# A change to a kernel

A Trainium2 kernel in Tile. Each change is traced through the code before it is run; then its result is given, and at the end why.

## The inputs

From the reference program:

~~~python
D_MODEL = 1024
BATCH = 1
SEQ = 256
DEPTH = 2
N_A = (DEPTH + 1) // 2
N_B = DEPTH // 2
HEAD_DIM = 64
A_GROUPS = 3
A_HEADS_PER_GROUP = 5
A_HEADS = A_GROUPS * A_HEADS_PER_GROUP
A_WIDTH = A_HEADS * HEAD_DIM
DILATED_PATTERNS = ((128, 1), (512, 4), (2048, 16))
QUERY_BLOCK = 128
ROT_DIM = HEAD_DIM // 4
ROPE_THETA = 500000.0
NEG_INF = -1e30
CHUNK = 128
GMLP_HALF = 2 * D_MODEL
GMLP_GROUPS = 8
N_EXPERT_GROUPS = 4
EXPERTS_PER_GROUP = 4
N_EXPERTS = N_EXPERT_GROUPS * EXPERTS_PER_GROUP
TOP_K_INNER = 2
D_EXPERT = 256
EPS = 1e-6
kernel_name = "hybrid_dilated_attn_gmlp_hmoe_encoder"
_drawn_inputs = setup_inputs
def setup_inputs(seed: int = 0) -> dict:
    key = jax.random.key(seed)
    ks = jax.random.split(key, 24)
    f32 = jnp.float32
    def nrm(k, shape, fan_in, s=1.0):
        return jax.random.normal(k, shape, f32) * (s * fan_in ** -0.5)
    def gain(k, shape):
        return 1.0 + 0.02 * jax.random.normal(k, shape, f32)
    D = D_MODEL
    return {
        "x": jax.random.normal(ks[0], (BATCH, SEQ, D), f32),
        "c": jax.random.normal(ks[1], (BATCH, D), f32),
        "norm_mix": gain(ks[2], (DEPTH, D)),
        "norm_ffn": gain(ks[3], (DEPTH, D)),
        "w_ada": nrm(ks[4], (DEPTH, D, 6 * D), D, 0.5),
        "b_ada": 0.01 * jax.random.normal(ks[5], (DEPTH, 6 * D), f32),
        "a_w_qkv": nrm(ks[6], (N_A, D, 3 * A_WIDTH), D),
        "a_w_o": nrm(ks[7], (N_A, A_WIDTH, D), A_WIDTH),
        "b_w_in": nrm(ks[8], (N_B, D, 2 * GMLP_HALF), D),
        "b_v_gain": gain(ks[9], (N_B, GMLP_HALF)),
        "b_w_s": nrm(ks[10], (N_B, GMLP_GROUPS, CHUNK, CHUNK), CHUNK),
        "b_b_s": 1.0 + 0.01 * jax.random.normal(ks[11], (N_B, GMLP_GROUPS, CHUNK), f32),
        "b_w_o": nrm(ks[12], (N_B, GMLP_HALF, D), GMLP_HALF),
        "r_w_group": nrm(ks[13], (DEPTH, D, N_EXPERT_GROUPS), D),
        "r_b_group": 0.01 * jax.random.normal(ks[14], (DEPTH, N_EXPERT_GROUPS), f32),
        "r_w_expert": nrm(ks[15], (DEPTH, N_EXPERT_GROUPS, D, EXPERTS_PER_GROUP), D),
        "r_b_expert": 0.01 * jax.random.normal(ks[16], (DEPTH, N_EXPERT_GROUPS, EXPERTS_PER_GROUP), f32),
        "e_w_gate": nrm(ks[17], (DEPTH, N_EXPERTS, D, D_EXPERT), D),
        "e_w_up": nrm(ks[18], (DEPTH, N_EXPERTS, D, D_EXPERT), D),
        "e_w_down": nrm(ks[19], (DEPTH, N_EXPERTS, D_EXPERT, D), D_EXPERT),
        "final_norm": gain(ks[20], (D,)),
    }
def setup_inputs(seed=0):
    import zlib
    import numpy as np
    out = dict(_drawn_inputs(seed))
    spreads = {}
    factors = {'norm_mix': 4.728,
     'norm_ffn': 3.771,
     'b_ada': 2.864,
     'b_v_gain': 8.0,
     'b_b_s': 8.0,
     'r_b_group': 5.013,
     'r_b_expert': 8.0,
     'final_norm': 2.951}
    for name, (base, spread) in spreads.items():
        noise = np.random.default_rng([zlib.crc32(name.encode()), seed]).standard_normal(out[name].shape)
        drawn = base * np.exp(spread * noise) if base else spread * noise
        out[name] = __import__('jax').numpy.asarray(drawn.astype(out[name].dtype))
    for name, factor in factors.items():
        out[name] = (out[name] * factor).astype(out[name].dtype)
    return out
~~~

## The kernel

This version passes the check below. Parts that the changes do not touch are left out, as marked.

~~~python
from contextlib import ExitStack
import concourse.bass as bass
import concourse.tile as tile
from concourse import mybir
from concourse._compat import with_exitstack
F32 = mybir.dt.float32
F32R = mybir.dt.float32r
BF16 = mybir.dt.bfloat16
I32 = mybir.dt.int32
U32 = mybir.dt.uint32
AF = mybir.ActivationFunctionType
OP = mybir.AluOpType
AX = mybir.AxisListType
PSUM = bass.MemoryType.PSUM
P = 128
D = 1024
T = 256
DC = D // P
NB = T // P
NH = 15
HD = 64
NE = 16
CAP = 64
NEG = -1e30
EPS = 1e-6
POS = (0, 2, 1)
W8, W4, K1 = 16, 8, 10
C_ID, C_TRI, C_IOTA, C_I4, C_COS, C_SIN, C_FOLD, C_N = 0, 128, 256, 320, 324, 340, 356, 388
K_B, K_NORM, K_VG, K_N = 0, 96, 128, 144
@with_exitstack
def encoder(ctx: ExitStack, tc: tile.TileContext, a: dict, out: bass.AP, dbg=None):
    nc = tc.nc
    ctx.enter_context(tc.manual_schedule())
    const = ctx.enter_context(tc.tile_pool(name="const", bufs=1))
    w8 = ctx.enter_context(tc.tile_pool(name="w8", bufs=W8))
    w4 = ctx.enter_context(tc.tile_pool(name="w4", bufs=W4))
    k1 = ctx.enter_context(tc.tile_pool(name="k1", bufs=K1))
    sm = ctx.enter_context(tc.tile_pool(name="sm", bufs=3))
    ps = ctx.enter_context(tc.tile_pool(name="ps", bufs=1, space=PSUM))
    def big(name, shape=(P, 2048), dt=F32):
        return w8.tile(list(shape), dt, name=name, tag="w8")
    def mid(name, shape=(P, D), dt=F32):
        return w4.tile(list(shape), dt, name=name, tag="w4")
    def small(name, shape=(P, T), dt=F32):
        return k1.tile(list(shape), dt, name=name, tag="k1")
    def warm(n):
        p = bank("warm")
        for _ in range(n):
            mm(p, zeros[:, 0:P], zeros, start=True, stop=True)
    def load(name, src, shape=(P, 2048)):
        t = big(name, shape)
        nc.sync.dma_start(t, src)
        return t
    def bank(name, shape=(P, 512)):
        return ps.tile(list(shape), F32, name=name, tag="b", bufs=4)
    def bank2(name, shape=(P, 1024)):
        return ps.tile(list(shape), F32, name=name, tag="s", bufs=2)
    mm = nc.tensor.matmul
    V, S, G = nc.vector, nc.scalar, nc.gpsimd
    def rows(src, n):
        return bass.AP(tensor=src.tensor, offset=src.offset, ap=[[0, P], [1, n]])
    X = [const.tile([P, D], F32, name=f"X{b}") for b in range(NB)]
    cact = const.tile([P, D], F32, name="cact")
    cst = const.tile([P, C_N], F32, name="cst")
# ... lines 65 to 68 left out
    cols = const.tile([P, K_N], F32, name="cols")
    nc.scalar.dma_start(cols, a["cols"])
    bp1 = const.tile([P, 96], F32, name="bp1")
    wr = const.tile([P, 2, DC, 32], F32, name="wr")
    rb = const.tile([P, 40], F32, name="rb")
    ident = cst[:, C_ID:C_ID + P]
    iota = cst[:, C_IOTA:C_IOTA + CAP]
    iota4 = cst[:, C_I4:C_I4 + 4]
    junk = const.tile([P, D], BF16, name="junk")
    nhalf = const.tile([P, 1], F32, name="nhalf")
    G.memset(nhalf, -0.5)
    tri = const.tile([P, P], BF16, name="tri")
    G.tensor_copy(tri, cst[:, C_TRI:C_TRI + P])
    ones = const.tile([P, P], BF16, name="ones")
    G.memset(ones, 1.0)
    zeros = const.tile([P, 512], BF16, name="zeros")
    G.memset(zeros, 0.0)
    LG = const.tile([P, NB, 8], F32, name="LG")
    G.memset(LG, NEG)
    LS = const.tile([P, NB, 8], F32, name="LS")
    G.memset(LS, NEG)
    modc = [const.tile([P, 48], F32, name=f"modc{l}") for l in range(2)]
    GS = {}
    ada_next = [0]
    gt = {}
    def ada_cols(l, i):
        if i < 8:
            return (i, 8 + i)
        if i < 12:
            return (16 + 2 * (i - 8), 17 + 2 * (i - 8))
        if i < 20:
            return (24 + i - 12, 32 + i - 12)
        return (40 + 2 * (i - 20), 41 + 2 * (i - 20))
    def gains(l, f, j0, j1):
        if (l, f) not in GS:
            GS[l, f] = (const.tile([P, DC], F32, name=f"G{l}{f}"), const.tile([P, DC], F32, name=f"B{l}{f}"))
        g, b = GS[l, f]
        sh, sc = (24, 32) if f else (0, 8)
        kb = K_B + 48 * l
        kn = K_NORM + 16 * l + 8 * f
        for j in [slice(j0, j1)]:
            o = lambda base: slice(base + j0, base + j1)
            V.tensor_tensor(g[:, j], modc[l][:, o(sc)], bp1[:, o(48 * l + sc)], op=OP.add)
            V.tensor_tensor(g[:, j], g[:, j], cols[:, o(kn)], op=OP.mult)
            V.tensor_tensor(b[:, j], modc[l][:, o(sh)], cols[:, o(kb + sh)], op=OP.add)
    def row_gate(l, f):
        c0 = 40 if f else 16
        col = sm.tile([P, DC], F32, name="gcol")
        V.tensor_tensor(col, modc[l][:, c0:c0 + 8], cols[:, K_B + 48 * l + c0:K_B + 48 * l + c0 + 8], op=OP.add)
        g = const.tile([P, D], F32, name=f"gt{l}{f}", tag="gt", bufs=2)
        for h in range(2):
            p = bank("pgt", (P, 4, P))
            for j in range(4):
                nc.tensor.transpose(p[:, j, :], col[:, 4 * h + j:4 * h + j + 1].to_broadcast([P, P]), ident)
            S.activation(g[:, h * 512:(h + 1) * 512], p.rearrange("p a b -> p (a b)"), AF.Copy)
        gt[l, f] = g
    def ada(n):
        for _ in range(n):
            if ada_next[0] >= 48:
                return
            l, i = divmod(ada_next[0], 24)
            ada_next[0] += 1
            ada_tile(l, i, load("wada", a["w_ada"][l, i]))
            if i == 7 and l > 0:
                gains(l, 0, 0, 8)
            elif i == 19:
                gains(l, 1, 0, 8)
    def ada_tile(l, i, w):
        for h, c in enumerate(ada_cols(l, i)):
            V.scalar_tensor_tensor(junk, w[:, h * D:(h + 1) * D], 1.0, cact, op0=OP.mult, op1=OP.mult,
                                   accum_out=modc[l][:, c:c + 1])
    def rstd_of(src, b):
        ss = sm.tile([P, 2], F32, name="ss")
        S.activation(junk, src, AF.Square, scale=1.0 / 32.0, accum_out=ss[:, 0:1])
        V.tensor_scalar_add(ss[:, 1:2], ss[:, 0:1], EPS)
        r = sm.tile([P, 1], F32, name="rstd")
        G.tensor_tensor(r, ss[:, 1:2], nhalf, op=OP.pow)
        return r
    def transpose_rows(xn, b, evac):
        for h in range(2):
            p = bank("ptr", (P, 4, P))
            for j in range(4):
                nc.tensor.transpose(p[:, j, :], xn[:, (4 * h + j) * P:(4 * h + j + 1) * P], ident)
            evac(b, h, p)
    def split(w, n, eng, m=P):
        hi, lo = mid("whi", dt=F32R), mid("wlo", dt=F32R)
        S.activation(hi[:m, :n], w, AF.Copy)
        eng.tensor_tensor(lo[:m, :n], w, hi[:m, :n].bitcast(F32), op=OP.subtract)
        return hi, lo
    def residual(y, g, b):
        t = mid("rt")
        for n in range(2):
            sl = slice(n * 512, (n + 1) * 512)
            V.tensor_tensor(t[:, sl], y[:, sl], g[:, sl], op=OP.mult)
            (V if n else G).tensor_tensor(X[b][:, sl], X[b][:, sl], t[:, sl], op=OP.add)
    RT = {}
    def router_prep(l):
        g, bb = GS[l, 1]
        wg = const.tile([P, DC, 32], F32, name="wg", tag="wg", bufs=1)
        V.tensor_tensor(wg, wr[:, l], g[:, :, None].to_broadcast([P, DC, 32]), op=OP.mult)
        p = bank("plb", (P, 20))
        for k in range(DC):
            mm(p, bb[:, k:k + 1].to_broadcast([P, P]), wr[:, l, k, 0:20], start=(k == 0), stop=(k == 7))
        lb = sm.tile([P, 20], F32, name="lb", bufs=1)
        V.tensor_tensor(lb, p, rb[:, 20 * l:20 * l + 20], op=OP.add)
        RT[l] = (wg, lb)
    def three(x, w):
        return ((x[0], w[0]), (x[0], w[1]), (x[1], w[0]))
    def attention():
# ... lines 178 to 183 left out
        def evac(b, h, p):
            o = xnT[:, 4 * h:4 * h + 4, b * P:(b + 1) * P]
            if h:
                V.tensor_copy(o, p)
            else:
                S.activation(o, p, AF.Copy)
# ... lines 190 to 195 left out
        def acc(b, n):
            return pq[b, n][:, :480] if n < 2 else pk[b][:, (n - 2) * 512:(n - 2) * 512 + 480]
        def project(o, j, w):
            for b in range(NB):
                for i, (x_, w_) in enumerate(three(hx, w)):
                    for n in range(2):
                        mm(o(b, n), x_[:, j, b * P:(b + 1) * P], w_[:, n * 480:(n + 1) * 480],
                           start=(j == 0 and i == 0), stop=(j == 7 and i == 2))
# ... lines 204 to 219 left out
        QK = [big("QK", (P, 30, HD)) for b in range(NB)]
# ... lines 221 to 229 left out
        VV = big("VV", (P, NB, 960))
        QT = [big("QT", (P, 8, T)) for _ in range(2)]
        def rope(b):
            r1, r2 = QK[b][:, :, 0:8], QK[b][:, :, 8:16]
            cos = cst[:, None, C_COS + 8 * b:C_COS + 8 * b + 8].to_broadcast([P, 30, 8])
            sin = cst[:, None, C_SIN + 8 * b:C_SIN + 8 * b + 8].to_broadcast([P, 30, 8])
            t = mid("rope", (P, 4, 30, 8))
            V.tensor_tensor(t[:, 0], r1, cos, op=OP.mult)
            V.tensor_tensor(t[:, 1], r2, sin, op=OP.mult)
            V.tensor_tensor(t[:, 2], r2, cos, op=OP.mult)
            V.tensor_tensor(t[:, 3], r1, sin, op=OP.mult)
            V.tensor_tensor(r1, t[:, 0], t[:, 1], op=OP.subtract)
            V.tensor_tensor(r2, t[:, 2], t[:, 3], op=OP.add)
        def turn_qk(b, u):
            p = bank2("pT", (P, 8, P))
            for c in range(8):
                w = P if c < 7 else HD
                src = QK[b].rearrange("p h d -> p (h d)")[:, u * 960 + c * P:u * 960 + c * P + w]
                nc.tensor.transpose(p[:w, c, :], src, ident)
            sl = slice(b * P, (b + 1) * P)
            S.activation(QT[u][:, 0:7, sl], p[:, 0:7, :], AF.Copy)
            V.tensor_copy(QT[u][:HD, 7, sl], p[:HD, 7, :])
# ... lines 252 to 275 left out
        def score(s):
            h, qb = divmod(s, 2)
            p = bank2("pS")
            for g in range(3):
                i = 3 * h + g
                r = slice((i % 2) * HD, (i % 2) * HD + HD)
                mm(p[:, POS[g] * T:(POS[g] + 1) * T], QT[0][r, i // 2, qb * P:(qb + 1) * P], QT[1][r, i // 2, :],
                   start=True, stop=True)
            return p
        def soften(s, p):
            e = mid("prob", (P, 768))
            mn = sm.tile([P, 1], F32, name="mn")
            V.tensor_tensor_reduce(e, p[:, :768], mask[:, s % 2, :], -0.125, -NEG, OP.add, OP.min, mn)
            tot[s] = sm.tile([P, 1], F32, name="tot")
            S.activation(e, e, AF.Exp, bias=mn, scale=-1.0, accum_out=tot[s])
            prob[s] = e
        def normalise(s):
            ri = sm.tile([P, 1], F32, name="ri")
            V.reciprocal(ri, tot.pop(s))
            V.tensor_scalar_mul(prob[s], prob[s], ri)
        def turn(s):
            h, qb = divmod(s, 2)
            if qb == 0:
                PT[h] = big("PT", (P, 6, T))
            e = prob.pop(s)
            for u in range(2):
                p = bank("pP", (P, 3, P))
                for c in range(3):
                    k = (3 * u + c) * P
                    nc.tensor.transpose(p[:, c, :], e[:, k:k + P], ident)
                S.activation(PT[h][:, 3 * u:3 * u + 3, qb * P:(qb + 1) * P], p, AF.Copy)
# ... lines 307 to 321 left out
        def load_wo(i):
            if i < 3:
                wo[i] = load("wo", a["w_o"][2 * i * P:(2 * i + 2) * P, :].rearrange("(k p) d -> p k d", p=P), (P, 2, D))
            else:
                wo[i] = big("wo", (P, 2, D))
                nc.sync.dma_start(wo[i][:, 0, :], a["w_o"][6 * P:7 * P, :])
                nc.sync.dma_start(wo[i][:HD, 1, :], a["w_o"][7 * P:7 * P + HD, :])
        def split_wo(c):
            m = P if c < 7 else HD
            return split(wo[c // 2][:m, c % 2, :], D, G, m)
# ... lines 332 to 362 left out
        for b in range(NB):
            for c in (6, 7):
                proj_out(y, b, ox, ws[c], c, P if c < 7 else HD, False, c == 7)
            residual(y[b], gt[0, 0], b)
    def proj_out(y, b, x, w, c, m, first, last):
        for i, (x_, w_) in enumerate(three(x, w)):
            for n in range(2):
                mm(y[b][:, n * 512:(n + 1) * 512], x_[:m, c, b * P:(b + 1) * P], w_[:m, n * 512:(n + 1) * 512],
                   start=(first and i == 0), stop=(last and i == 2))
    def gating():
        g, bb = GS[1, 0]
        hx = (big("hhi", (P, DC, T), F32R), big("hlo", (P, DC, T), F32R))
        rs = [rstd_of(X[b], b) for b in range(NB)]
        xn = [mid("xn") for b in range(NB)]
        for b in range(NB):
            V.tensor_scalar_mul(xn[b], X[b], rs[b])
        def evac(b, h, p):
            t = mid("hk", (P, 4, P))
            for j in range(4):
                k = 4 * h + j
                if j % 2:
                    S.activation(t[:, j, :], p[:, j, :], AF.Identity, bias=bb[:, k:k + 1], scale=g[:, k:k + 1])
                else:
                    V.tensor_scalar(t[:, j, :], p[:, j, :], g[:, k:k + 1], bb[:, k:k + 1],
                                    op0=OP.mult, op1=OP.add)
            o = hx[0][:, 4 * h:4 * h + 4, b * P:(b + 1) * P]
            S.activation(o, t, AF.Copy)
            V.tensor_tensor(hx[1][:, 4 * h:4 * h + 4, b * P:(b + 1) * P], t, o.bitcast(F32), op=OP.subtract)
        for b in range(NB):
            transpose_rows(xn[b], b, evac)
        win, ws = {}, {}
        def fetch(i):
            if i < 32:
                t = i // 2
                if i % 2 == 0:
                    win[t] = load("win", a["w_in"][t])
                ws[i] = split(win[t][:, (i % 2) * D:(i % 2 + 1) * D], D, G)
                if i % 2:
                    del win[t]
        wo, wos = {}, {}
        def fetch_o(c):
            if c < 16:
                if c % 2 == 0:
                    wo[c // 2] = load("bwo", a["b_wo"][c // 2], (P, 2, D))
                wos[c] = split(wo[c // 2][:, c % 2, :], D, G)
        vv = [big("vv") for b in range(NB)]
        st = [sm.tile([P, 4, 6], F32, name="bst") for b in range(NB)]
        fetch(0)
        fetch(1)
        for n in range(4):
            pv = [bank("pvv") for b in range(NB)]
            for q in range(4):
                i = 4 * n + q
                fetch(i + 2)
                w = ws.pop(i)
                for b in range(NB):
                    for k in range(2):
                        kc = 2 * q + k
                        for u, (x_, w_) in enumerate(three(hx, w)):
                            mm(pv[b], x_[:, kc, b * P:(b + 1) * P], w_[:, k * 512:(k + 1) * 512],
                               start=(kc == 0 and u == 0), stop=(kc == 7 and u == 2))
            for b in range(NB):
                S.activation(vv[b][:, n * 512:(n + 1) * 512], pv[b], AF.Gelu)
                V.bn_stats(st[b][:, n, :], vv[b][:, n * 512:(n + 1) * 512])
            ada(2)
        for b in range(NB):
            mv = sm.tile([P, 2], F32, name="bmv")
            V.bn_aggr(mv, st[b].rearrange("p a b -> p (a b)"))
            r = sm.tile([P, 2], F32, name="lrs")
            V.tensor_scalar_add(r[:, 0:1], mv[:, 1:2], EPS)
            G.tensor_tensor(r[:, 1:2], r[:, 0:1], nhalf, op=OP.pow)
            V.tensor_scalar(vv[b], vv[b], mv[:, 0:1], r[:, 1:2], op0=OP.subtract, op1=OP.mult)
        wb = big("wb", (P, 2, 8, P))
        wsb, bsb = wb[:, 0], wb[:, 1]
        nc.sync.dma_start(wsb, a["w_s"])
        nc.sync.dma_start(bsb, rows(a["b_s"], D))
        gx = ([big("ghi", (P, 8, T), F32R) for _ in range(2)], [big("glo", (P, 8, T), F32R) for _ in range(2)])
        uT = {}
        def gate_chunk(c):
            p = bank("pvs", (P, T))
            for b in range(NB):
                mm(p[:, b * P:(b + 1) * P], vv[b][:, c * P:(c + 1) * P], wsb[:, c // 2, :], start=True, stop=True)
            t = small("gch", (P, NB, P))
            V.scalar_tensor_tensor(t, p.rearrange("p (b q) -> p b q", b=NB), cols[:, K_VG + c:K_VG + c + 1],
                                   bsb[:, c // 2:c // 2 + 1, :].to_broadcast([P, NB, P]), op0=OP.mult, op1=OP.add)
            tf = t.rearrange("p b q -> p (b q)")
            V.tensor_tensor(tf, tf, uT[c // 4][:, c % 4, :], op=OP.mult)
            hi = gx[0][c // 8][:, c % 8, :]
            S.activation(hi, tf, AF.Copy)
            V.tensor_tensor(gx[1][c // 8][:, c % 8, :], tf, hi.bitcast(F32), op=OP.subtract)
        for n in range(4):
            pu = [bank("pu", (P, 2, T)) for _ in range(2)]
            for q in range(4):
                i = 16 + 4 * n + q
# ... lines 457 to 460 left out
                for k in range(2):
                    kc = 2 * q + k
                    for f in range(4):
                        for u, (x_, w_) in enumerate(three(hx, w)):
                            mm(pu[f // 2][:, f % 2, :], w_[:, k * 512 + f * P:k * 512 + (f + 1) * P], x_[:, kc, :],
                               start=(kc == 0 and u == 0 and f % 2 == 0), stop=(kc == 7 and u == 2),
                               skip_group_check=True)
                if n > 0:
                    gate_chunk(4 * (n - 1) + q)
            uT[n] = mid("uT", (P, 4, T))
            for u in range(2):
                S.activation(uT[n][:, 2 * u:2 * u + 2, :], pu[u], AF.Gelu)
            ada(1)
        y = [bank2("y") for b in range(NB)]
        for c in range(16):
# ... lines 476 to 478 left out
            if 2 <= c < 5:
                gate_chunk(11 + c)
            xg = (gx[0][c // 8], gx[1][c // 8])
            for b in range(NB):
                if c < 14:
# ... lines 484 to 494 left out
    def experts(l):
        g, bb = GS[l, 1]
# ... lines 497 to 518 left out
        L = sm.tile([P, NB, 16], F32, name="L", bufs=1)
        for b in range(NB):
            mm(pt[:, b, :], lt[:, b * P:(b + 1) * P], cst[:, C_FOLD:C_FOLD + 32], start=True, stop=True)
        for b in range(NB):
            V.scalar_tensor_tensor(LG[:, b, 0:4], pt[:, b, 0:4], rs[b], lb[:, 0:4], op0=OP.mult, op1=OP.add)
        for b in range(NB):
            V.scalar_tensor_tensor(L[:, b, :], pt[:, b, 4:20], rs[b], lb[:, 4:20], op0=OP.mult, op1=OP.add)
        xnf = big("xnf", (P, NB, D))
        xhi = big("xhi", (P, NB, D), F32R)
        xlo = big("xlo", (P, NB, D), F32R)
        for b in range(NB):
            S.activation(xnf[:, b, :], X[b], AF.Copy, scale=rs[b])
            S.activation(xhi[:, b, :], X[b], AF.Copy, scale=rs[b])
            G.tensor_tensor(xlo[:, b, :], xnf[:, b, :], xhi[:, b, :].bitcast(F32), op=OP.subtract)
        m8 = sm.tile([P, 2, NB, 8], F32, name="m8", bufs=1)
        i8 = sm.tile([P, 2, NB, 8], U32, name="i8", bufs=1)
        for b in range(NB):
            V.max(m8[:, 0, b, :], LG[:, b, :])
        for b in range(NB):
            V.max_index(i8[:, 0, b, :], m8[:, 0, b, :], LG[:, b, :])
        fi = sm.tile([P, 3, NB], F32, name="fi", bufs=1)
        V.tensor_copy(fi[:, 0, :], i8[:, 0, :, 0])
        ohg = sm.tile([P, NB, 4], F32, name="ohg", bufs=1)
        i4 = iota4[:, None, :].to_broadcast([P, NB, 4])
        V.tensor_tensor(ohg, i4, fi[:, 0, :, None].to_broadcast([P, NB, 4]), op=OP.is_equal)
        tmp = sm.tile([P, NB, 4, 4], F32, name="tmp", bufs=1)
        for b in range(NB):
            V.tensor_tensor(tmp[:, b], L[:, b, :].rearrange("p (g e) -> p e g", e=4),
                            ohg[:, b, None, :].to_broadcast([P, 4, 4]), op=OP.mult)
        V.tensor_reduce(LS[:, :, 0:4], tmp, axis=AX.X, op=OP.add)
        for b in range(NB):
            V.max(m8[:, 1, b, :], LS[:, b, :])
        for b in range(NB):
            V.max_index(i8[:, 1, b, :], m8[:, 1, b, :], LS[:, b, :])
        V.tensor_copy(fi[:, 1:3, :], i8[:, 1, :, 0:2].rearrange("p b k -> p k b"))
        oh = sm.tile([P, 2, NB, 4], F32, name="oh", bufs=1)
        for k in range(2):
            V.tensor_tensor(oh[:, k], i4, fi[:, 1 + k, :, None].to_broadcast([P, NB, 4]), op=OP.is_equal)
        ain = sm.tile([P, NB, 4], F32, name="ain", bufs=1)
        V.tensor_tensor(ain, oh[:, 0], oh[:, 1], op=OP.add)
        a16 = sm.tile([P, NB, 4, 4], BF16, name="a16", bufs=1)
        for b in range(NB):
            V.tensor_tensor(a16[:, b], ohg[:, b, :, None].to_broadcast([P, 4, 4]),
                            ain[:, b, None, :].to_broadcast([P, 4, 4]), op=OP.mult)
        af = a16.rearrange("p b g e -> p b (g e)")
        pr = bank("pr", (P, NB, NE))
        mm(pr[:, 0, :], tri, af[:, 0, :], start=True, stop=True)
        mm(pr[:, 1, :], ones, af[:, 0, :], start=True, stop=False)
        mm(pr[:, 1, :], tri, af[:, 1, :], start=False, stop=True)
        rk = sm.tile([P, NB, NE], F32, name="rk", bufs=1)
        V.tensor_tensor(rk, pr, af, op=OP.mult)
        sel = big("sel", (P, NB, NE, CAP), F32R)
        for h in range(2):
            for b in range(NB):
                es = slice(8 * h, 8 * h + 8)
                V.tensor_tensor(sel[:, b, es, :], iota[:, None, :].to_broadcast([P, 8, CAP]),
                                rk[:, b, es, None].to_broadcast([P, 8, CAP]), op=OP.is_equal)
        z = sm.tile([P, NB, 5], F32, name="z", bufs=1)
        V.tensor_tensor(z[:, :, 0:4], LG[:, :, 0:4], m8[:, 0, :, 0:1].to_broadcast([P, NB, 4]), op=OP.subtract)
        V.tensor_tensor(z[:, :, 4:5], m8[:, 1, :, 1:2], m8[:, 1, :, 0:1], op=OP.subtract)
        S.activation(z, z, AF.Exp)
        dn = sm.tile([P, 2, NB], F32, name="dn", bufs=1)
        V.tensor_reduce(dn[:, 0, :], z[:, :, 0:4], axis=AX.X, op=OP.add)
        V.tensor_scalar_add(dn[:, 1, :], z[:, :, 4], 1.0)
        V.reciprocal(dn, dn)
        V.tensor_tensor(dn[:, 0, :], dn[:, 0, :], dn[:, 1, :], op=OP.mult)
        V.tensor_tensor(dn[:, 1, :], dn[:, 0, :], z[:, :, 4], op=OP.mult)
        for k in range(2):
            V.tensor_tensor(oh[:, k], oh[:, k], dn[:, k, :, None].to_broadcast([P, NB, 4]), op=OP.mult)
        V.tensor_tensor(oh[:, 0], oh[:, 0], oh[:, 1], op=OP.add)
        gate = sm.tile([P, NB, 4, 4], F32, name="gate", bufs=1)
        for b in range(NB):
            V.tensor_tensor(gate[:, b], ohg[:, b, :, None].to_broadcast([P, 4, 4]),
                            oh[:, 0, b, None, :].to_broadcast([P, 4, 4]), op=OP.mult)
        gf = gate.rearrange("p b g e -> p b (g e)")
        sg = big("sg", (P, NB, NE, CAP))
        for h in range(4):
            for b in range(NB):
                es = slice(4 * h, 4 * h + 4)
                G.tensor_tensor(sg[:, b, es, :], sel[:, b, es, :].bitcast(F32),
                                gf[:, b, es, None].to_broadcast([P, 4, CAP]), op=OP.mult)
        pc = bank("pc", (P, NE))
        for b in range(NB):
            mm(pc, ones, af[:, b, :], start=(b == 0), stop=(b == 1))
        mc = sm.tile([P, 2, 8], F32, name="mc", bufs=1)
        V.tensor_reduce(mc[:, 0, :], pc.rearrange("p (q e) -> p q e", e=2), axis=AX.X, op=OP.max)
        nx = sm.tile([P, 8], I32, name="nx", bufs=1)
        V.tensor_scalar(mc[:, 1, :], mc[:, 0, :], CAP + 0.5, None, op0=OP.is_gt)
        V.scalar_tensor_tensor(mc[:, 1, :], mc[:, 0, :], 2 * CAP + 0.5, mc[:, 1, :], op0=OP.is_gt, op1=OP.add)
        V.scalar_tensor_tensor(nx, mc[:, 0, :], 3 * CAP + 0.5, mc[:, 1, :], op0=OP.is_gt, op1=OP.add)
        self_ = sel.rearrange("p b e c -> p b (e c)")
        sgf = sg.rearrange("p b e c -> p b (e c)")
        xeT, wts, pgu = {}, {}, {}
        def gather(q, part=None):
            if not part:
                xeT[q] = big("xeT", (P, DC, T))
            for h in range(4) if part is None else (2 * part, 2 * part + 1):
                p = bank("pg", (P, 2, T))
                for u in range(2):
                    d = 2 * h + u
                    for b in range(NB):
                        for xi, x_ in enumerate((xhi, xlo)):
                            mm(p[:, u, :], x_[:, b, d * P:(d + 1) * P], self_[:, b, q * T:(q + 1) * T],
                               start=(b == 0 and xi == 0), stop=(b == 1 and xi == 1), skip_group_check=True)
                for u in range(2):
                    d = 2 * h + u
                    if u:
                        S.activation(xeT[q][:, d, :], p[:, u, :], AF.Identity, bias=bb[:, d:d + 1],
                                     scale=g[:, d:d + 1])
                    else:
                        V.tensor_scalar(xeT[q][:, d, :], p[:, u, :], g[:, d:d + 1], bb[:, d:d + 1],
                                        op0=OP.mult, op1=OP.add)
        def weights(p, part):
            if part == 0:
                wts[p] = {}
                for k2 in range(2):
                    for e in range(2):
                        wts[p][e, k2] = load("wgu", a["e_gu"][l, 2 * p + e, k2])
            else:
                for e in range(2):
                    wts[p][e] = load("wdn", a["e_dn"][l, 2 * p + e], (P, 2, D))
        def gate_up(p, o, x, c0, k0, k1):
            for k in range(k0, k1):
                for e in range(2):
                    mm(o[e * CAP:(e + 1) * CAP, :], x[:, k, c0 + e * CAP:c0 + (e + 1) * CAP],
                       wts[p][e, k // 4][:, (k % 4) * 512:(k % 4 + 1) * 512], start=(k == 0), stop=(k == 7),
                       skip_group_check=True)
        def slots(src):
            t = bank("pst", (P, T))
            for b in range(NB):
                nc.tensor.transpose(t[:, b * P:(b + 1) * P], src(b), ident)
            gs_ = sm.tile([P, 1], F32, name="gs", bufs=4)
            S.activation(junk[:, :T], t, AF.Copy, accum_out=gs_)
            st = small("ST", dt=F32R)
            V.tensor_scalar(st, t, 0.0, None, op0=OP.is_gt)
            return gs_, st
        def activate(o, gs_):
            s = small("silu")
            S.activation(s, o[:, 0:T], AF.Silu)
            V.scalar_tensor_tensor(s, o[:, T:2 * T], gs_, s, op0=OP.mult, op1=OP.mult)
            return s
        def turn(s):
            t = bank("pat", (P, 2, P))
            for f in range(2):
                nc.tensor.transpose(t[:, f, :], s[:, f * P:(f + 1) * P], ident)
            o = small("atT", (P, 2, P))
            V.tensor_copy(o, t)
            return o
        def down(p, at):
            hi, lo = mid("yhi", dt=F32R), mid("ylo", dt=F32R)
            for n in range(2):
                t = bank("pd")
                for f in range(2):
                    for e in range(2):
                        mm(t[e * CAP:(e + 1) * CAP, :], at[:, f, e * CAP:(e + 1) * CAP],
                           wts[p][e][:, f, n * 512:(n + 1) * 512], start=(f == 0), stop=(f == 1),
                           skip_group_check=True)
                sl = slice(n * 512, (n + 1) * 512)
                S.activation(hi[:, sl], t, AF.Copy)
                V.tensor_tensor(lo[:, sl], t, hi[:, sl].bitcast(F32), op=OP.subtract)
            return hi, lo
        y = [bank2("y") for b in range(NB)]
        def scatter(st, Y, first, last):
            for b in range(NB):
                for xi in range(2):
                    for n in range(2):
                        mm(y[b][:, n * 512:(n + 1) * 512], st[:, b * P:(b + 1) * P],
                           Y[xi][:, n * 512:(n + 1) * 512], start=(first and xi == 0),
                           stop=(last and xi == 1), skip_group_check=True)
        def extra(p):
            v = nc.values_load(nx[0:1, p:p + 1], min_val=0, max_val=3)
            with tc.If(v > 0):
                rx = sm.tile([P, NB, 2], F32, name="rx", bufs=1)
                V.tensor_copy(rx, rk[:, :, 2 * p:2 * p + 2])
                with tc.For_i(0, v, 1):
                    V.tensor_scalar_add(rx, rx, -float(CAP))
                    sx = small("sx", (P, NB, 2, CAP), F32R)
                    gx = small("gx", (P, NB, 2, CAP))
                    for b in range(NB):
                        V.tensor_tensor(sx[:, b], iota[:, None, :].to_broadcast([P, 2, CAP]),
                                        rx[:, b, :, None].to_broadcast([P, 2, CAP]), op=OP.is_equal)
                        V.tensor_tensor(gx[:, b], sx[:, b].bitcast(F32),
                                        gf[:, b, 2 * p:2 * p + 2, None].to_broadcast([P, 2, CAP]), op=OP.mult)
                    sxf = sx.rearrange("p b e c -> p b (e c)")
                    gxf = gx.rearrange("p b e c -> p b (e c)")
                    xe = mid("xe", (P, DC, P))
                    for d in range(DC):
                        t = bank("pgx", (P, P))
                        for b in range(NB):
                            for xi, x_ in enumerate((xhi, xlo)):
                                mm(t, x_[:, b, d * P:(d + 1) * P], sxf[:, b, :], start=(b == 0 and xi == 0),
                                   stop=(b == 1 and xi == 1))
                        V.tensor_scalar(xe[:, d, :], t, g[:, d:d + 1], bb[:, d:d + 1], op0=OP.mult, op1=OP.add)
                    gs_, st = slots(lambda b: gxf[:, b, :])
                    o = bank("pgux")
                    gate_up(p, o, xe, 0, 0, 8)
                    scatter(st, down(p, turn(activate(o, gs_))), False, False)
        gather(0)
        nxt = slots(lambda b: sgf[:, b, 0:P])
        for b in range(NB):
            for n in range(2):
                mm(y[b][:, n * 512:(n + 1) * 512], zeros[:, 0:P], zeros, start=True, stop=False,
                   skip_group_check=True)
        prev = None
        weights(0, 0)
        for p in range(8):
            gs_, st = nxt
            weights(p, 1)
            pgu[p] = bank("pgu")
            gate_up(p, pgu[p], xeT[p // 2], (p % 2) * P, 0, 8)
            act = activate(pgu[p], gs_)
            if p + 1 < 8:
                nxt = slots(lambda b: sgf[:, b, (p + 1) * P:(p + 2) * P])
            if p < 6:
                gather(p // 2 + 1, p % 2)
            at = turn(act)
            if prev:
                scatter(*prev, False, False)
            prev = (st, down(p, at))
            if p < 7:
                weights(p + 1, 0)
            extra(p)
            if p == 5:
                row_gate(l, 1)
        scatter(*prev, False, True)
        for b in range(NB):
            residual(y[b], gt[l, 1], b)
    attention()
    if dbg: dbg("X_attn", X)
    experts(0)
# ... lines 749 to 753 left out
    fn = const.tile([P, D], F32, name="fn", tag="gt", bufs=2)
    nc.scalar.dma_start(fn, rows(a["final_norm"], D))
    for b in range(NB):
        r = rstd_of(X[b], b)
        o = big("o", (P, D))
        V.scalar_tensor_tensor(o, X[b], r, fn, op0=OP.mult, op1=OP.mult)
        nc.sync.dma_start(out[b * P:(b + 1) * P, :], o)
def _layout(np, i):
    f = lambda n: np.asarray(i[n])
    ada = f("w_ada").transpose(0, 2, 1).reshape(2, 6, DC, P, D)
    tiles = []
    for s in (0, 3):
        tiles.append(np.stack([ada[:, s], ada[:, s + 1]], axis=3))
        tiles.append(ada[:, s + 2].reshape(2, 4, 2, P, D).transpose(0, 1, 3, 2, 4))
    w_ada = np.concatenate(tiles, axis=1).reshape(2, 24, P, 2 * D)
    perm = [g * 5 + h for h in range(5) for g in range(3)]
    qkv = f("a_w_qkv")[0].reshape(D, 3, NH, HD)[:, :, perm, :].reshape(DC, P, 3, NH * HD)
    w_qk = qkv[:, :, 0:2].reshape(DC, P, 2 * NH * HD)
    w_v = qkv[:, :, 2].reshape(4, 2, P, NH * HD).transpose(0, 2, 1, 3)
    w_o = f("a_w_o")[0].reshape(NH, HD, D)[perm].reshape(NH * HD, D)
# ... lines 774 to 776 left out
    b_wo = f("b_w_o")[0].reshape(8, 2, P, D).transpose(0, 2, 1, 3)
    gu = np.stack([f("e_w_gate"), f("e_w_up")], axis=3).reshape(2, NE, 2, 4, P, 512)
    e_gu = gu.transpose(0, 1, 2, 4, 3, 5).reshape(2, NE, 2, P, 2048)
    e_dn = f("e_w_down").reshape(2, NE, 2, P, D).transpose(0, 1, 3, 2, 4).reshape(2, NE, P, 2048)
    w_r = np.zeros((P, 2, DC, 32), np.float32)
    w_r[..., 0:4] = f("r_w_group").reshape(2, DC, P, 4).transpose(2, 0, 1, 3)
    w_r[..., 4:20] = f("r_w_expert").transpose(0, 2, 1, 3).reshape(2, DC, P, 16).transpose(2, 0, 1, 3)
    rb = np.concatenate([f("r_b_group"), f("r_b_expert").reshape(2, 16)], axis=1).reshape(1, 40)
    col = lambda v, n: v.reshape(n, P).T
    cols = np.concatenate([col(f("b_ada").reshape(-1), 96)]
                          + [col(f(n)[l], DC) for l in range(2) for n in ("norm_mix", "norm_ffn")]
# ... lines 788 to 807 left out
def kernel(**inputs):
    import numpy as np
    import concourse.bacc as bacc
    from concourse.bass_utils import run_bass_kernel_spmd
    arrays = _layout(np, inputs)
    nc = bacc.Bacc("TRN2", target_bir_lowering=False, num_devices=1)
    a = {n: nc.dram_tensor(n, v.shape, F32, kind="ExternalInput").ap() for n, v in arrays.items()}
    out = nc.dram_tensor("out", (T, D), F32, kind="ExternalOutput").ap()
    with tile.TileContext(nc) as tc:
        encoder(tc, a, out)
    r = run_bass_kernel_spmd(nc, [arrays], core_ids=[0])
    return r.results[0]["out"].reshape(1, T, D)
~~~

## The check

Each version is built for the chip and then run in the instruction-level simulator with its race detector on. The run must end, and the outputs must be finite and agree with the reference within bounds. A version can fail by a data race, a semaphore race, a deadlock, NaN or inf, wrong values, a read of memory that it has not written, or a refusal by the build. The simulator fills memory that was never written with NaN and refuses most reads of bytes that still belong to an earlier tile. Tile gives a tile its slot at its first write; tiles of one tag take their slots in the order in which the code first writes them, while other ready work may be reordered; a deadlock over slots is found when the kernel is built. The race detector takes semaphore waits and drains, with what follows from them, as order. Queue order serves between TensorE's matmuls and transposes, except in the row-tile case below; on another engine it does not order a compute instruction's write after an earlier compute instruction's read, whatever the distance. It also counts as data races, when nothing orders them, two engines on one PSUM bank and 32-partition quadrant, reads included; two matmuls from different row tiles of one tiling mode into one bank and quadrant; and two Pool instructions in which different Q7 cores both read or both write the same 16 partitions, the cores being counted from each operand's start partition. A wait on an engine's compute instruction covers its earlier compute instructions. Most reads of SBUF or PSUM bytes last written under another tensor's name are refused, padding included.

## Change 1, to the kernel above

~~~diff
--- before.py
+++ after.py
@@ -20,11 +20,12 @@
 NH = 15
 HD = 64
 NE = 16
-CAP = 64
+CAP = 32
+SL = 2 * CAP
 NEG = -1e30
 EPS = 1e-6
 POS = (0, 2, 1)
-W8, W4, K1 = 16, 8, 10
+W8, W4, K1 = 16, 8, 8
 C_ID, C_TRI, C_IOTA, C_I4, C_COS, C_SIN, C_FOLD, C_N = 0, 128, 256, 320, 324, 340, 356, 388
 K_B, K_NORM, K_VG, K_N = 0, 96, 128, 144
 @with_exitstack
@@ -83,6 +84,11 @@
     G.memset(ones, 1.0)
     zeros = const.tile([P, 512], BF16, name="zeros")
     G.memset(zeros, 0.0)
+    sg = [const.tile([P, NB, 2, SL], F32, name=f"sg{i}") for i in range(3)]
+    for t in sg:
+        G.memset(t, 0.0)
+    sx = const.tile([P, NB, 2, SL], F32R, name="sx")
+    G.memset(sx.bitcast(F32), 0.0)
     LG = const.tile([P, NB, 8], F32, name="LG")
     G.memset(LG, NEG)
     LS = const.tile([P, NB, 8], F32, name="LS")
@@ -406,6 +412,7 @@
                     wo[c // 2] = load("bwo", a["b_wo"][c // 2], (P, 2, D))
                 wos[c] = split(wo[c // 2][:, c % 2, :], D, G)
         vv = [big("vv") for b in range(NB)]
+        gx = ([big("ghi", (P, 8, T), F32R) for _ in range(2)], [big("glo", (P, 8, T), F32R) for _ in range(2)])
         st = [sm.tile([P, 4, 6], F32, name="bst") for b in range(NB)]
         fetch(0)
         fetch(1)
@@ -436,7 +443,6 @@
         wsb, bsb = wb[:, 0], wb[:, 1]
         nc.sync.dma_start(wsb, a["w_s"])
         nc.sync.dma_start(bsb, rows(a["b_s"], D))
-        gx = ([big("ghi", (P, 8, T), F32R) for _ in range(2)], [big("glo", (P, 8, T), F32R) for _ in range(2)])
         uT = {}
         def gate_chunk(c):
             p = bank("pvs", (P, T))
@@ -562,12 +568,11 @@
                             ain[:, b, None, :].to_broadcast([P, 4, 4]), op=OP.mult)
         af = a16.rearrange("p b g e -> p b (g e)")
         pr = bank("pr", (P, NB, NE))
-        mm(pr[:, 0, :], tri, af[:, 0, :], start=True, stop=True)
-        mm(pr[:, 1, :], ones, af[:, 0, :], start=True, stop=False)
-        mm(pr[:, 1, :], tri, af[:, 1, :], start=False, stop=True)
+        for b in range(NB):
+            mm(pr[:, b, :], tri, af[:, b, :], start=True, stop=True)
         rk = sm.tile([P, NB, NE], F32, name="rk", bufs=1)
         V.tensor_tensor(rk, pr, af, op=OP.mult)
-        sel = big("sel", (P, NB, NE, CAP), F32R)
+        sel = mid("sel", (P, NB, NE, CAP), F32R)
         for h in range(2):
             for b in range(NB):
                 es = slice(8 * h, 8 * h + 8)
@@ -591,43 +596,39 @@
             V.tensor_tensor(gate[:, b], ohg[:, b, :, None].to_broadcast([P, 4, 4]),
                             oh[:, 0, b, None, :].to_broadcast([P, 4, 4]), op=OP.mult)
         gf = gate.rearrange("p b g e -> p b (g e)")
-        sg = big("sg", (P, NB, NE, CAP))
-        for h in range(4):
+        def weigh(p):
+            t = sg[p % 3]
+            es = slice(2 * p, 2 * p + 2)
             for b in range(NB):
-                es = slice(4 * h, 4 * h + 4)
-                G.tensor_tensor(sg[:, b, es, :], sel[:, b, es, :].bitcast(F32),
-                                gf[:, b, es, None].to_broadcast([P, 4, CAP]), op=OP.mult)
-        pc = bank("pc", (P, NE))
-        for b in range(NB):
-            mm(pc, ones, af[:, b, :], start=(b == 0), stop=(b == 1))
+                G.tensor_tensor(t[:, b, :, b * CAP:(b + 1) * CAP], sel[:, b, es, :].bitcast(F32),
+                                gf[:, b, es, None].to_broadcast([P, 2, CAP]), op=OP.mult)
+            return t
+        pc = bank("pc", (P, NB, NE))
+        mm(pc, ones, af, start=True, stop=True)
+        mb = sm.tile([P, NB, 8], F32, name="mb", bufs=1)
+        V.tensor_reduce(mb, pc.rearrange("p b (q e) -> p b q e", e=2), axis=AX.X, op=OP.max)
         mc = sm.tile([P, 2, 8], F32, name="mc", bufs=1)
-        V.tensor_reduce(mc[:, 0, :], pc.rearrange("p (q e) -> p q e", e=2), axis=AX.X, op=OP.max)
+        V.tensor_tensor(mc[:, 0, :], mb[:, 0, :], mb[:, 1, :], op=OP.max)
         nx = sm.tile([P, 8], I32, name="nx", bufs=1)
         V.tensor_scalar(mc[:, 1, :], mc[:, 0, :], CAP + 0.5, None, op0=OP.is_gt)
         V.scalar_tensor_tensor(mc[:, 1, :], mc[:, 0, :], 2 * CAP + 0.5, mc[:, 1, :], op0=OP.is_gt, op1=OP.add)
         V.scalar_tensor_tensor(nx, mc[:, 0, :], 3 * CAP + 0.5, mc[:, 1, :], op0=OP.is_gt, op1=OP.add)
-        self_ = sel.rearrange("p b e c -> p b (e c)")
-        sgf = sg.rearrange("p b e c -> p b (e c)")
         xeT, wts, pgu = {}, {}, {}
-        def gather(q, part=None):
-            if not part:
-                xeT[q] = big("xeT", (P, DC, T))
-            for h in range(4) if part is None else (2 * part, 2 * part + 1):
-                p = bank("pg", (P, 2, T))
-                for u in range(2):
-                    d = 2 * h + u
-                    for b in range(NB):
-                        for xi, x_ in enumerate((xhi, xlo)):
-                            mm(p[:, u, :], x_[:, b, d * P:(d + 1) * P], self_[:, b, q * T:(q + 1) * T],
-                               start=(b == 0 and xi == 0), stop=(b == 1 and xi == 1), skip_group_check=True)
-                for u in range(2):
-                    d = 2 * h + u
-                    if u:
-                        S.activation(xeT[q][:, d, :], p[:, u, :], AF.Identity, bias=bb[:, d:d + 1],
-                                     scale=g[:, d:d + 1])
-                    else:
-                        V.tensor_scalar(xeT[q][:, d, :], p[:, u, :], g[:, d:d + 1], bb[:, d:d + 1],
-                                        op0=OP.mult, op1=OP.add)
+        def gather(o, d0, d1):
+            for d in range(d0, d1):
+                if d % 4 == 0:
+                    xeT[o, d // 4] = big("xeT", (P, 4, 8, SL))
+                p = bank("pg", (P, 8, SL))
+                for b in range(NB):
+                    for xi, x_ in enumerate((xhi, xlo)):
+                        mm(p[:, :, b * CAP:(b + 1) * CAP], x_[:, b, d * P:(d + 1) * P],
+                           sel[:, b, 8 * o:8 * o + 8, :], start=(b == 0 and xi == 0), stop=(xi == 1),
+                           skip_group_check=True)
+                t = xeT[o, d // 4][:, d % 4]
+                if d % 2:
+                    S.activation(t, p, AF.Identity, bias=bb[:, d:d + 1], scale=g[:, d:d + 1])
+                else:
+                    V.tensor_scalar(t, p, g[:, d:d + 1], bb[:, d:d + 1], op0=OP.mult, op1=OP.add)
         def weights(p, part):
             if part == 0:
                 wts[p] = {}
@@ -637,16 +638,15 @@
             else:
                 for e in range(2):
                     wts[p][e] = load("wdn", a["e_dn"][l, 2 * p + e], (P, 2, D))
-        def gate_up(p, o, x, c0, k0, k1):
-            for k in range(k0, k1):
+        def gate_up(p, o, x):
+            for k in range(DC):
                 for e in range(2):
-                    mm(o[e * CAP:(e + 1) * CAP, :], x[:, k, c0 + e * CAP:c0 + (e + 1) * CAP],
-                       wts[p][e, k // 4][:, (k % 4) * 512:(k % 4 + 1) * 512], start=(k == 0), stop=(k == 7),
-                       skip_group_check=True)
-        def slots(src):
-            t = bank("pst", (P, T))
+                    mm(o[e * SL:(e + 1) * SL, :], x(k, e), wts[p][e, k // 4][:, (k % 4) * 512:(k % 4 + 1) * 512],
+                       start=(k == 0), stop=(k == 7), skip_group_check=True)
+        def slots(src, t=None):
+            t = bank("pst", (P, T)) if t is None else t[:, 0:T]
             for b in range(NB):
-                nc.tensor.transpose(t[:, b * P:(b + 1) * P], src(b), ident)
+                nc.tensor.transpose(t[:, b * P:(b + 1) * P], src[:, b].rearrange("p e c -> p (e c)"), ident)
             gs_ = sm.tile([P, 1], F32, name="gs", bufs=4)
             S.activation(junk[:, :T], t, AF.Copy, accum_out=gs_)
             st = small("ST", dt=F32R)
@@ -657,20 +657,20 @@
             S.activation(s, o[:, 0:T], AF.Silu)
             V.scalar_tensor_tensor(s, o[:, T:2 * T], gs_, s, op0=OP.mult, op1=OP.mult)
             return s
-        def turn(s):
-            t = bank("pat", (P, 2, P))
+        def turn(s, t=None):
+            t = bank("pat", (P, 2, P)) if t is None else t[:, 0:T].rearrange("p (f q) -> p f q", f=2)
             for f in range(2):
                 nc.tensor.transpose(t[:, f, :], s[:, f * P:(f + 1) * P], ident)
             o = small("atT", (P, 2, P))
             V.tensor_copy(o, t)
             return o
-        def down(p, at):
+        def down(p, at, ts=(None, None)):
             hi, lo = mid("yhi", dt=F32R), mid("ylo", dt=F32R)
             for n in range(2):
-                t = bank("pd")
+                t = bank("pd") if ts[n] is None else ts[n]
                 for f in range(2):
                     for e in range(2):
-                        mm(t[e * CAP:(e + 1) * CAP, :], at[:, f, e * CAP:(e + 1) * CAP],
+                        mm(t[e * SL:(e + 1) * SL, :], at[:, f, e * SL:(e + 1) * SL],
                            wts[p][e][:, f, n * 512:(n + 1) * 512], start=(f == 0), stop=(f == 1),
                            skip_group_check=True)
                 sl = slice(n * 512, (n + 1) * 512)
@@ -692,54 +692,72 @@
                 V.tensor_copy(rx, rk[:, :, 2 * p:2 * p + 2])
                 with tc.For_i(0, v, 1):
                     V.tensor_scalar_add(rx, rx, -float(CAP))
-                    sx = small("sx", (P, NB, 2, CAP), F32R)
-                    gx = small("gx", (P, NB, 2, CAP))
+                    gx = small("gx", (P, NB, 2, SL))
                     for b in range(NB):
-                        V.tensor_tensor(sx[:, b], iota[:, None, :].to_broadcast([P, 2, CAP]),
+                        V.tensor_tensor(sx[:, b, :, b * CAP:(b + 1) * CAP], iota[:, None, :].to_broadcast([P, 2, CAP]),
                                         rx[:, b, :, None].to_broadcast([P, 2, CAP]), op=OP.is_equal)
+                    for b in range(NB):
                         V.tensor_tensor(gx[:, b], sx[:, b].bitcast(F32),
-                                        gf[:, b, 2 * p:2 * p + 2, None].to_broadcast([P, 2, CAP]), op=OP.mult)
+                                        gf[:, b, 2 * p:2 * p + 2, None].to_broadcast([P, 2, SL]), op=OP.mult)
                     sxf = sx.rearrange("p b e c -> p b (e c)")
-                    gxf = gx.rearrange("p b e c -> p b (e c)")
-                    xe = mid("xe", (P, DC, P))
-                    for d in range(DC):
-                        t = bank("pgx", (P, P))
+                    xr = mid("xr")
+                    tx = [bank("px") for _ in range(3)]
+                    for n in range(2):
+                        t = tx[n]
                         for b in range(NB):
                             for xi, x_ in enumerate((xhi, xlo)):
-                                mm(t, x_[:, b, d * P:(d + 1) * P], sxf[:, b, :], start=(b == 0 and xi == 0),
+                                mm(t, sxf[:, b, :], x_[:, b, n * 512:(n + 1) * 512], start=(b == 0 and xi == 0),
                                    stop=(b == 1 and xi == 1))
-                        V.tensor_scalar(xe[:, d, :], t, g[:, d:d + 1], bb[:, d:d + 1], op0=OP.mult, op1=OP.add)
-                    gs_, st = slots(lambda b: gxf[:, b, :])
-                    o = bank("pgux")
-                    gate_up(p, o, xe, 0, 0, 8)
-                    scatter(st, down(p, turn(activate(o, gs_))), False, False)
-        gather(0)
-        nxt = slots(lambda b: sgf[:, b, 0:P])
+                        if n:
+                            V.tensor_copy(xr[:, n * 512:(n + 1) * 512], t)
+                        else:
+                            S.activation(xr[:, n * 512:(n + 1) * 512], t, AF.Copy)
+                    xe = mid("xe", (P, DC, P))
+                    for h in range(2):
+                        t = tx[2 - 2 * h].rearrange("p (a b) -> p a b", a=4)
+                        for j in range(4):
+                            nc.tensor.transpose(t[:, j, :], xr[:, (4 * h + j) * P:(4 * h + j + 1) * P], ident)
+                        for j in range(4):
+                            d = 4 * h + j
+                            if j % 2:
+                                S.activation(xe[:, d, :], t[:, j, :], AF.Identity, bias=bb[:, d:d + 1],
+                                             scale=g[:, d:d + 1])
+                            else:
+                                V.tensor_scalar(xe[:, d, :], t[:, j, :], g[:, d:d + 1], bb[:, d:d + 1],
+                                                op0=OP.mult, op1=OP.add)
+                    gs_, st = slots(gx, tx[1])
+                    gate_up(p, tx[2], lambda k, e: xe[:, k, e * SL:(e + 1) * SL])
+                    scatter(st, down(p, turn(activate(tx[2], gs_), tx[1]), (tx[0], tx[2])), False, False)
+        weights(0, 0)
+        gather(0, 0, 8)
+        nxt = slots(weigh(0))
+        sgn = weigh(1)
         for b in range(NB):
             for n in range(2):
                 mm(y[b][:, n * 512:(n + 1) * 512], zeros[:, 0:P], zeros, start=True, stop=False,
                    skip_group_check=True)
         prev = None
-        weights(0, 0)
         for p in range(8):
             gs_, st = nxt
+            pgu[p] = bank("pgu")
+            gate_up(p, pgu[p], lambda k, e: xeT[p // 4, k // 4][:, k % 4, 2 * (p % 4) + e, :])
             weights(p, 1)
-            pgu[p] = bank("pgu")
-            gate_up(p, pgu[p], xeT[p // 2], (p % 2) * P, 0, 8)
+            if p < 7:
+                weights(p + 1, 0)
+            extra(p)
             act = activate(pgu[p], gs_)
             if p + 1 < 8:
-                nxt = slots(lambda b: sgf[:, b, (p + 1) * P:(p + 2) * P])
-            if p < 6:
-                gather(p // 2 + 1, p % 2)
+                nxt = slots(sgn)
+                if p + 2 < 8:
+                    sgn = weigh(p + 2)
+            if p < 4:
+                gather(1, 2 * p, 2 * p + 2)
+            if p == 5:
+                row_gate(l, 1)
             at = turn(act)
             if prev:
                 scatter(*prev, False, False)
             prev = (st, down(p, at))
-            if p < 7:
-                weights(p + 1, 0)
-            extra(p)
-            if p == 5:
-                row_gate(l, 1)
         scatter(*prev, False, True)
         for b in range(NB):
             residual(y[b], gt[l, 1], b)
~~~

### Trace

1. Hunks in order.
 - CAP becomes 32, SL=64, K1 goes from 10 to 8.
 - New const tiles: three `sg` and one `sx` (F32R), zeroed on Pool.
 - `gx` of gating is declared earlier.
 - Ranks `pr` are per block; `sel` moves from tag w8 to w4.
 - `weigh` replaces the one-shot gate product; `pc` has a block axis, with new `mb`.
 - `gather` writes `xeT[o, d//4]` of (P,4,8,64).
 - `gate_up`, `slots`, `turn`, `down` take SL and optional PSUM tiles.
 - `extra` gathers by rows into `xr`, transposes, and reuses three `px` banks.
 - The main loop is reordered: `extra(p)` now runs before `activate`.

2. Ranks and overflow. `mm(pr[:, b, :], tri, af[:, b, :], start=True, stop=True)` ranks a token inside its block only. Does the second start damage `pr[:,0]`? It clears written bits of the bank, not data (the Trainium skill, PSUM page), and block 0 has no further matmul. A block count is at most 128. Thresholds 32.5, 64.5, 96.5 give nx from 0 to 3, and 4*32=128 covers every rank. `mc[:,0]` takes the max over both blocks and both experts of a pair, so no token is dropped.

3. Slot layout. Block b, rank r goes to slot 32b+r-1 of 64 per expert. In `gather`, output `p[:, :, b*CAP:(b+1)*CAP]` is 8x32=256 columns and the moving operand `sel[:, b, 8*o:8*o+8, :]` is 8x32. Bank (8,64) is 512 floats, one bank. Only b=0, xi=0 has start. For b=1, xi=0, are the bits clear on its columns? The start cleared the whole bank on all four quadrants, and b=0 set only its own strided columns, so b=1 overwrites, then xi=1 adds. All 512 columns are written before `p` is evacuated.

4. Indexing of `xeT`. For p=0: o=0, experts 0 and 1. For p=3: o=0, local 6 and 7. For p=7: o=1, local 6 and 7, experts 14 and 15, matching `e_gu[l, 2*p+e]`. Octet 1 chunks come at p=0..3 as d=0,1; 2,3; 4,5; 6,7; new tiles arise at d=0 and d=4. First use is p=4. The lambda is called inside the same trip, so its p is right. Output partitions `e*SL` are 0 and 64, the former quadrants.

5. Zero halves of `sg` and `sx`. Does anything read an unwritten half? `G.memset(t, 0.0)` covers all of each tile. `weigh` writes only `[:, b, :, b*CAP:(b+1)*CAP]`, the same half for every p and layer, so the other half stays zero. The source of `slots` is [P,2,64] flattened to 128, and each slot row has at most one token: `gs_` is that gate and `st` is its indicator. Rotation: trip p transposes `weigh(p+1)` and then writes sg[(p+2)%3]; its older reader was `slots` for p-1, tracked by tile history. All Pool operands start at partition 0, so the cores keep their own partitions.

6. `sx` type. It is zeroed through `.bitcast(F32)` and its live half is written as F32R by VectorE. Zero is unchanged by rounding. Whether a builder check objects to the bitcast producer is not stated by the Trainium skill; nothing printed refuses it.

7. PSUM count. Tag b has 4 banks. At `extra(p)`, `pgu[p]` is live because `activate` comes later, plus tx[0..2]: 4 in all. Earlier `pst`, `pg`, `pd` banks have evacuations before this point that depend on nothing later. Inside, with tx=(A,B,C): row gather to A and B; transposes h=0 to C, h=1 to A; `slots` in B; gate/up in C; `turn` in B; `down` in A and C. Is C overwritten too soon? `activate` reads C before `turn`, which feeds `down`. Does B lose `slots`' data? Both readers precede `turn` in code and the tile's dependencies hold the transpose back. No fifth bank is asked for. Tag s holds y[0] and y[1] throughout, 4 banks.

8. w8 slots. The heaviest point is p=3 at `weights(4,0)`: xhi, xlo 2, xeT 4, wgu[3] 4 (held for `extra(3)`), wdn[3] 2, wgu[4] 4: 16 of 16. At p=2: 2+3+4+2+4=15, and xeT[1,1] makes 16. xnf ends with xlo; wdn[2] ends with `down(2)`, earlier. It fits exactly, with no waiter depending on later code.

9. w4 and k1. At `extra(p)`: sel 1 (needed by `weigh(7)` until p=5), prev pair 2, xr, xe, yhi, ylo: 7 of 8. A fixed rotation would hit sel at the ninth tile, but slots come from a free pool. k1: prev ST, current ST, gx, ST, silu, atT are 6 of 8. Outside: prev ST, current ST, silu, next ST, atT are 5. Gating uses one `gch` per call.

10. Gating's moved `gx`. A slot is taken at first write, so the earlier declaration alone moves nothing in the printed lines; the name is still local and bound before use.

11. Space in bytes. w8 131072, w4 32768, k1 8192, visible const about 34704 (sg and sx 4096 included), sm about 2560: 209296 against about 212992. Net growth is about 2112. The remainder is about 3696; unseen const tiles could use some, so the total is not complete.

12. `extra` arithmetic. Trip 1 takes rx=rk-32, so ranks 33..64 match iota 1..32. Each trip rewrites the whole live half of both blocks; `gx` is fully written at [P,2,64] per b. `xr` is slots by 1024 dims, from stationary [128 tokens,128 slots] and moving 512. Transposed chunks get the same g and bb. The split at h: tx[2], then tx[0], whose first content went into `xr`. `scatter` adds onto y already started by the zeros matmuls.

13. `pc`: ones by `af` [P,2,16] into [P,2,16]; the reduction over e yields [P,2,8]. Shapes agree, and only one PSUM input is used. The iota filling in `_layout` is left out; 32 of its 64 printed columns are read.

14. Weighing. No failing place was found. Riskiest is `pgu[p]` held across `extra` with three more banks, closed by `tx = [bank("px") for _ in range(3)]` and reuse of those three, making four exactly. Remaining doubt lies in the F32R memset, hidden const space and hidden iota. The forecast is a pass.

Verdict before the run: it passes the check (chance of passing: 81 in 100).

### Result

The version passed the check.

## Why change 1 passed

A near version deadlocked:

~~~text
DeadlockException: Deadlock detected!
Tile pgx_1571 (needed by I-1549, BassTileConditionalBlock from kernel.py::690) is waiting for a slot of tag 'b' of pool 'ps' (bufs=4); only 1 of that tag's slots is held (by pgu_1506), but this control-flow block can't start until as many are free as its body uses.
If the tiles on a line above must be live at the same time, raise bufs= for their tag or give some of them another tag.
  line 834, in kernel: with tile.TileContext(nc) as tc:
~~~

From that version to this one (the hunks that bear on the fault; one other is left out):

~~~diff
--- before.py
+++ after.py
@@ -644,6 +644,6 @@
                     mm(o[e * SL:(e + 1) * SL, :], x(k, e), wts[p][e, k // 4][:, (k % 4) * 512:(k % 4 + 1) * 512],
                        start=(k == 0), stop=(k == 7), skip_group_check=True)
-        def slots(src):
-            t = bank("pst", (P, T))
+        def slots(src, t=None):
+            t = bank("pst", (P, T)) if t is None else t[:, 0:T]
             for b in range(NB):
                 nc.tensor.transpose(t[:, b * P:(b + 1) * P], src[:, b].rearrange("p e c -> p (e c)"), ident)
@@ -658,6 +658,6 @@
             V.scalar_tensor_tensor(s, o[:, T:2 * T], gs_, s, op0=OP.mult, op1=OP.mult)
             return s
-        def turn(s):
-            t = bank("pat", (P, 2, P))
+        def turn(s, t=None):
+            t = bank("pat", (P, 2, P)) if t is None else t[:, 0:T].rearrange("p (f q) -> p f q", f=2)
             for f in range(2):
                 nc.tensor.transpose(t[:, f, :], s[:, f * P:(f + 1) * P], ident)
@@ -665,8 +665,8 @@
             V.tensor_copy(o, t)
             return o
-        def down(p, at):
+        def down(p, at, ts=(None, None)):
             hi, lo = mid("yhi", dt=F32R), mid("ylo", dt=F32R)
             for n in range(2):
-                t = bank("pd")
+                t = bank("pd") if ts[n] is None else ts[n]
                 for f in range(2):
                     for e in range(2):
@@ -702,6 +702,7 @@
                     sxf = sx.rearrange("p b e c -> p b (e c)")
                     xr = mid("xr")
+                    tx = [bank("px") for _ in range(3)]
                     for n in range(2):
-                        t = bank("pgx")
+                        t = tx[n]
                         for b in range(NB):
                             for xi, x_ in enumerate((xhi, xlo)):
@@ -714,5 +715,5 @@
                     xe = mid("xe", (P, DC, P))
                     for h in range(2):
-                        t = bank("pxe", (P, 4, P))
+                        t = tx[2 - 2 * h].rearrange("p (a b) -> p a b", a=4)
                         for j in range(4):
                             nc.tensor.transpose(t[:, j, :], xr[:, (4 * h + j) * P:(4 * h + j + 1) * P], ident)
@@ -725,8 +726,7 @@
                                 V.tensor_scalar(xe[:, d, :], t[:, j, :], g[:, d:d + 1], bb[:, d:d + 1],
                                                 op0=OP.mult, op1=OP.add)
-                    gs_, st = slots(gx)
-                    o = bank("pgux")
-                    gate_up(p, o, lambda k, e: xe[:, k, e * SL:(e + 1) * SL])
-                    scatter(st, down(p, turn(activate(o, gs_))), False, False)
+                    gs_, st = slots(gx, tx[1])
+                    gate_up(p, tx[2], lambda k, e: xe[:, k, e * SL:(e + 1) * SL])
+                    scatter(st, down(p, turn(activate(tx[2], gs_), tx[1]), (tx[0], tx[2])), False, False)
         weights(0, 0)
         gather(0, 0, 8)
~~~

The place most likely to break was PSUM tag `b`, which has `bufs=4`. In the main loop `pgu[p] = bank("pgu")` is filled by `gate_up` before `extra(p)` but read only by `act = activate(pgu[p], gs_)` after it. One bank therefore stays held across the conditional block.

The near version's body called `bank` nine times: `pgx` twice, `pxe` twice, `pst`, `pgux`, `pat`, and `pd` twice. Its message says only one slot is held, "by pgu_1506", but the block "can't start until as many are free as its body uses". That rule comes from the message. Three were free and the block still could not start, so its body needed more than three; the message prints no such count. The block waited for `pgu`, and `pgu`'s reader stands after the block. Tile found this while building, so no program resulted.

Here `tx = [bank("px") for _ in range(3)]` is the body's only allocation from that tag, and three plus `pgu` is four. `slots(gx, tx[1])`, `turn(..., tx[1])` and `down(..., (tx[0], tx[2]))` reuse those tiles. Each bank's earlier content is read before its reuse: `xr` copies drain `tx[0]` and `tx[1]`, `xe` drains `tx[2]` and `tx[0]`, `slots` reads `tx[1]`, and `activate` reads `tx[2]`.

On a chip. No chip run of this version is shown, and a pass in the simulator leaves that open.

The trace in hindsight. The forecast was right. Step 7 decided it: `pgu[p]` held across `extra`, plus three `tx` banks, is four. It counted live banks and did not state the block rule that the message shows.

Step 8 is false: "16 of 16" at `weights(4,0)` counts `xeT` as 4, but `gate_up` of p=3, the last reader of octet 0, is already written. That leaves 2+2+4+2+4=14. "makes 16" at p=2 is also false: `extra(2)` has ended the use of `wgu[2]`, giving 2+3+2+4+1=12. The peak of the expert loop in code order is 15, at `weights(2,0)` and `weights(3,0)`.

The pass settles the F32R memset through a bitcast, the hidden const space and the iota filling, which steps 6, 11 and 13 left open.

To carry over. When a consumer is moved past a conditional block, add the slots still held across the block by tiles that its body does not use to the slots its body uses of the same tag (at most `bufs`). The sum must not pass `bufs`, or the block cannot start.
